# A change to a kernel

A Trainium2 kernel in Tile for eight cores. Each change is traced through the code before it is run; then its result is given, and at the end why.

## The inputs

From the reference program:

~~~python
D_MODEL = 1024
BATCH = 1
SEQ = 512
DEPTH = 1
EPS = 1e-6
CONV_WIDTH = D_MODEL
CONV_K = 3
GDN_HEADS = 8
GDN_DK = 128
GDN_DV = 128
GDN_CONV_K = 4
GDN_CHUNK = 64
GDN_QK = GDN_HEADS * GDN_DK
GDN_VW = GDN_HEADS * GDN_DV
D_FF = 256 * ((8 * D_MODEL // 3 + 255) // 256)
FFN_CONV_K = 3
IN_SPLITS = (CONV_WIDTH, CONV_WIDTH, CONV_WIDTH, GDN_QK, GDN_QK, GDN_VW, GDN_VW, GDN_HEADS, GDN_HEADS, D_MODEL, D_MODEL)
IN_WIDTH = sum(IN_SPLITS)
kernel_name = "hybrid_shortconv_gdn_gated_merge_convffn"
_drawn_inputs = setup_float32
def setup_float32(seed: int = 0) -> dict:
    key = jax.random.key(0)
    ks = jax.random.split(key, 16)
    f32 = jnp.float32
    nrm = lambda k, shape, scale: jax.random.normal(k, shape, f32) * scale
    x = jax.random.normal(ks[0], (BATCH, SEQ, D_MODEL), f32)
    norm_mix_g = 1.0 + nrm(ks[1], (DEPTH, D_MODEL), 0.02)
    w_in = nrm(ks[2], (DEPTH, D_MODEL, IN_WIDTH), D_MODEL ** -0.5)
    conv_a_w = nrm(ks[3], (DEPTH, CONV_K, CONV_WIDTH), CONV_K ** -0.5)
    gdn_conv_w = nrm(ks[4], (DEPTH, GDN_CONV_K, 2 * GDN_QK + GDN_VW), GDN_CONV_K ** -0.5)
    gdn_A_log = jnp.log(jax.random.uniform(ks[5], (DEPTH, GDN_HEADS), f32, 1.0, 16.0))
    dt = jnp.exp(jax.random.uniform(ks[6], (DEPTH, GDN_HEADS), f32, np.log(1e-3), np.log(1e-1)))
    gdn_dt_bias = dt + jnp.log(-jnp.expm1(-dt))
    gdn_norm_g = 1.0 + nrm(ks[7], (DEPTH, GDN_DV), 0.02)
    w_a_out = nrm(ks[8], (DEPTH, CONV_WIDTH, D_MODEL), CONV_WIDTH ** -0.5)
    w_b_out = nrm(ks[9], (DEPTH, GDN_VW, D_MODEL), GDN_VW ** -0.5)
    w_o = nrm(ks[10], (DEPTH, D_MODEL, D_MODEL), D_MODEL ** -0.5)
    norm_ffn_g = 1.0 + nrm(ks[11], (DEPTH, D_MODEL), 0.02)
    w_up = nrm(ks[12], (DEPTH, D_MODEL, 2 * D_FF), D_MODEL ** -0.5)
    ffn_conv_w = nrm(ks[13], (DEPTH, FFN_CONV_K, 2 * D_FF), FFN_CONV_K ** -0.5)
    w_down = nrm(ks[14], (DEPTH, D_FF, D_MODEL), D_FF ** -0.5)
    norm_final_g = 1.0 + nrm(ks[15], (D_MODEL,), 0.02)
    return {"x": x, "norm_mix_g": norm_mix_g, "w_in": w_in, "conv_a_w": conv_a_w,
            "gdn_conv_w": gdn_conv_w, "gdn_A_log": gdn_A_log, "gdn_dt_bias": gdn_dt_bias,
            "gdn_norm_g": gdn_norm_g, "w_a_out": w_a_out, "w_b_out": w_b_out, "w_o": w_o,
            "norm_ffn_g": norm_ffn_g, "w_up": w_up, "ffn_conv_w": ffn_conv_w, "w_down": w_down,
            "norm_final_g": norm_final_g}
def setup_float32(seed=0):
    import zlib
    import numpy as np
    out = dict(_drawn_inputs(seed))
    spreads = {}
    factors = {'gdn_norm_g': 8.0, 'norm_ffn_g': 4.185, 'norm_final_g': 2.856}
    for name, (base, spread) in spreads.items():
        noise = np.random.default_rng([zlib.crc32(name.encode()), seed]).standard_normal(out[name].shape)
        drawn = base * np.exp(spread * noise) if base else spread * noise
        out[name] = __import__('jax').numpy.asarray(drawn.astype(out[name].dtype))
    for name, factor in factors.items():
        out[name] = (out[name] * factor).astype(out[name].dtype)
    return out
def setup_inputs():
    return {k: jnp.asarray(v).astype(jnp.bfloat16) for k, v in setup_float32(0).items()}
~~~

## The kernel

This version passes the check below.

~~~python
import concourse.tile as tile
import concourse.bass as bass
from concourse import mybir
from concourse.libnrt import PhysicalAddress
from concourse.replica_groups import get_dma_mask_from_physical, logical_to_physical_core_id
BF = mybir.dt.bfloat16
F32 = mybir.dt.float32
AF = mybir.ActivationFunctionType
OP = mybir.AluOpType
GROUPS = [list(range(8))]
EPS = 1e-6
FF = 352
FT = ((0, 128), (128, 128), (256, 96))
def input_shard_spec():
    return {}
def kernel(tc, ins, outs):
    nc = tc.nc
    with tc.manual_schedule():
        _body(tc, nc, ins, outs)
def _body(tc, nc, ins, outs):
    V, S, P, T, Q = nc.vector, nc.scalar, nc.gpsimd, nc.tensor, nc.sync
    mm = T.matmul
    with tc.sbuf_pool(name="sb", bufs=1) as sb, tc.psum_pool(name="ps", bufs=8) as pp:
        def st(name, shape, dt=BF):
            return sb.tile(shape, dt, name=name)
        def t2k(name, shape, dt=F32):
            return sb.tile(shape, dt, name=name, tag="t2k", bufs=13)
        def t1k(name, shape, dt=BF):
            return sb.tile(shape, dt, name=name, tag="t1k", bufs=30)
        def bank(name, dt=F32):
            return pp.tile([128, 512 if dt == F32 else 1024], dt, name=name, tag="ps")
        def after(dma, dep):
            tc.add_manual_dep(dma.ins, dep.ins.name, mybir.DependencyInfo(mybir.DependencyClass.Sync, mybir.DependencyReason.DATA), reason="pace")
        blk = lambda t, b: t[:, b * 128:(b + 1) * 128]
        f4 = lambda t: t[:].rearrange("p b s -> p (b s)")
        v8 = lambda t: t.rearrange("p (s f) -> p s f", f=64)
        def bc(m):
            return m.unsqueeze(1).to_broadcast([128, 4, 128])
        S.preload_act_table_set("natural_log_exp_and_others")
        x = ins["x"]
        xs = sb.tile([128, 4, 1024], BF, name="xs", tag="big8")
        for b in range(4):
            Q.dma_start(out=xs[:, b, :], in_=x[0, b * 128:(b + 1) * 128, :])
        prm0 = st("prm0", [8, 128])
        prm1 = st("prm1", [8, 128])
        prm2 = st("prm2", [16, 128])
        S.dma_start(out=prm0[:], in_=ins["norm_mix_g"][0].rearrange("(k p) -> k p", p=128))
        S.dma_start(out=prm1[:], in_=ins["norm_ffn_g"][0].rearrange("(k p) -> k p", p=128))
        S.dma_start(out=prm2[15:16, :], in_=ins["gdn_norm_g"][0:1, :])
        warm = t1k("warm", [128, 512])
        V.memset(warm[:], 0.0)
        ident = st("ident", [128, 128])
        P.memset(ident[:], 1.0)
        P.affine_select(ident[:], ident[:], [[-1, 128]], OP.is_equal, 0.0, base=0, channel_multiplier=1)
        onesb = st("onesb", [128, 128])
        V.memset(onesb[:], 1.0)
        epst = st("epst", [128, 1], F32)
        V.memset(epst[:], EPS)
        nhalf = st("nhalf", [128, 4], F32)
        V.memset(nhalf[:], -0.5)
        pads = {}
        for n in ("kp", "qp", "vp"):
            pads[n] = st(n, [128, 515])
            V.memset(pads[n][:, 0:3], 0.0)
        up_ = st("up_", [128, 514])
        V.memset(up_[:, 0:2], 0.0)
        pads["up_"] = up_
        pid = Q.partition_id()
        w_in = ins["w_in"][0].rearrange("(k p) c -> p k c", p=128)
        def load_w(name, col):
            t = t2k(name, [128, 8, 128], BF)
            Q.dma_start(out=t[:], in_=w_in[:, :, bass.ds(pid * 128 + col, 128)])
            return t
        wk = load_w("wk", 4096)
        wab = st("wab", [128, 8, 16])
        Q.dma_start(out=wab[:], in_=w_in[:, :, 7168:7184])
        wq = load_w("wq", 3072)
        wv = load_w("wv", 5120)
        wz = load_w("wz", 6144)
        wcg = load_w("wcg", 1024)
        wxv = load_w("wxv", 2048)
        wbg = load_w("wbg", 0)
        wg = st("wg", [128, 8, 256])
        Q.dma_start(out=wg[:], in_=w_in[:, :, bass.ds(pid * 256 + 7184, 256)])
        pidp = P.partition_id()
        prm3 = st("prm3", [6, FF])
        gcw = ins["gdn_conv_w"][0].rearrange("t (g c) -> t g c", c=1024)
        P.dma_start(out=prm2[0:12, :], in_=gcw[:, :, bass.ds(pidp * 128, 128)])
        P.dma_start(out=prm2[12:15, :], in_=ins["conv_a_w"][0][:, bass.ds(pidp * 128, 128)])
        alog = st("alog", [128, 1])
        dtb = st("dtb", [128, 1])
        P.dma_start(out=dtb[:], in_=ins["gdn_dt_bias"][0, bass.ds(pidp, 1)].partition_broadcast(128))
        P.dma_start(out=alog[:], in_=ins["gdn_A_log"][0, bass.ds(pidp, 1)].partition_broadcast(128))
        every = st("every", [128, 8, 512])
        def mask(name, inside, outside, *conds):
            t = st(name, [128, 128])
            P.memset(t[:], inside)
            for size, base, up in conds:
                sg = 1 if up else -1
                P.affine_select(t[:], t[:], [[-sg * size, 128 // size], [0, size]] if size > 1 else [[-sg, 128]], OP.is_ge, outside, base=-sg * base, channel_multiplier=sg)
            return t[:]
        tri = mask("tri", 1.0, 0.0, (1, 0, False))
        posm = mask("posm", 0.0, 1e30, (1, 1, True))
        negm = mask("negm", 0.0, -1e30, (1, 0, False))
        m1 = mask("m1", 1.0, 0.0, (2, 1, False), (1, 1, True))
        xrow = st("xrow", [128, 1, 1024])
        def load_sq(name, key):
            ts = []
            src = ins[key][0].rearrange("(k p) c -> p k c", p=128)
            for h in range(4):
                t = sb.tile([128, 2, 1024], BF, name=f"{name}{h}", tag="wbig", bufs=15)
                Q.dma_start(out=t[:], in_=src[:, 2 * h:2 * h + 2, :])
                ts += [t[:, 0, :], t[:, 1, :]]
            return ts
        wa = load_sq("wa", "w_a_out")
        wb = load_sq("wb", "w_b_out")
        wo = load_sq("wo", "w_o")
        wu = st("wu", [128, 8, 2 * FF])
        gfin = st("gfin", [128, 256])
        def load_wu(i, h, dep):
            wup = ins["w_up"][0].rearrange("(k p) c -> p k c", p=128)
            after(Q.dma_start(out=wu[:, 4 * h:4 * h + 4, i * FF:(i + 1) * FF], in_=wup[:, 4 * h:4 * h + 4, bass.ds(pid * FF + i * 2816, FF)]), dep)
        wd = {}
        wdn = ins["w_down"][0].rearrange("(r f) c -> f r c", f=FF)
        wd_list = [(t, h, a) for t in range(3) for h in range(4) for a in range(2)]
        wd_tile = {}
        def load_wd(cnt, dep=None, pair=True):
            while cnt > 0:
                t, h, a = wd_list.pop(0)
                o, n = FT[t]
                if a == 0:
                    wd_tile[t, h] = sb.tile([128, 2, 1024], BF, name=f"wd{t}_{h}", tag="wbig", bufs=15)
                w_ = wd_tile[t, h]
                e_ = a + 1
                if a == 0 and pair and cnt >= 2:
                    wd_list.pop(0)
                    e_ = 2
                d = Q.dma_start(out=w_[0:n, a:e_], in_=wdn[o:o + n, 2 * h + a:2 * h + e_, :])
                if dep is not None:
                    after(d, dep)
                for c in range(a, e_):
                    wd[t, 2 * h + c] = w_[0:n, c, :]
                cnt -= e_ - a
        load_wd(3)
        pw = bank("pw")
        def warm_pe(n):
            for _ in range(n):
                mm(pw[:], warm[:, 0:128], warm[:], start=True, stop=True)
        warm_pe(4)
        prmT0 = st("prmT0", [128, 8], F32)
        xT = sb.tile([128, 4, 8, 128], BF, name="xT", tag="bigx")
        ss = st("ss", [128, 4], F32)
        r = st("r", [128, 4], F32)
        rhi = st("rhi", [128, 4])
        rlo = st("rlo", [128, 4])
        junk = st("junk", [128, 1024])
        prmT2 = st("prmT2", [128, 16], F32)
        dg = st("dg", [128, 12, 128])
        KT, QT, VT, CT = (1, 4, 7, 10), (0, 3, 6, 9), (2, 5, 8, 11), (12, 13, 14)
        junk3 = st("junk3", [128, 1024])
        V.scalar_tensor_tensor(junk3[:], xs[:, 0, :], 1.0 / 1024, xs[:, 0, :], OP.mult, OP.mult, accum_out=ss[:, 0:1])
        for b in range(1, 4):
            S.activation(junk[:], xs[:, b, :], AF.Square, scale=1.0 / 32, accum_out=ss[:, b:b + 1])
        S.activation(r[:], ss[:], AF.Ln, bias=epst[:])
        S.activation(r[:], r[:], AF.Exp, scale=-0.5)
        eA = st("eA", [128, 1], F32)
        S.activation(eA[:], alog[:], AF.Exp)
        for b in range(4):
            pth = []
            for hf in range(2):
                if b >= 2 or hf == 0:
                    pt = bank(f"ptx{b}{hf}", BF)
                pth.append(pt)
                for k in range(4 * hf, 4 * hf + 4):
                    T.transpose(pt[:, k * 128:(k + 1) * 128], xs[:, b, k * 128:(k + 1) * 128], ident[:])
            if b == 0:
                p0 = bank("pt0", BF)
                T.transpose(p0[:, 0:8], prm0[:], ident[0:8, 0:8])
                V.tensor_copy(prmT0[:], p0[:, 0:8])
            for hf in range(2):
                k0 = 4 * hf
                if b == 3 and hf == 0:
                    V.tensor_copy(rhi[:], r[:])
                    V.tensor_tensor(rlo[:], r[:], rhi[:], OP.subtract)
                if b == 3 and hf == 1:
                    for k in range(4, 8):
                        S.mul(xT[:, b, k, :], pth[1][:, k * 128:(k + 1) * 128], prmT0[:, k:k + 1])
                else:
                    V.tensor_tensor(xT[:, b, k0:k0 + 4, :], pth[hf][:, k0 * 128:(k0 + 4) * 128].rearrange("p (k s) -> p k s", s=128), prmT0[:, k0:k0 + 4].unsqueeze(2).to_broadcast([128, 4, 128]), OP.mult)
            if b == 1:
                p2 = bank("pt2", BF)
                T.transpose(p2[:, 0:16], prm2[0:16, :], ident[0:16, 0:16])
                V.tensor_copy(prmT2[:], p2[:, 0:16])
        for a in KT:
            P.tensor_scalar(dg[:, a, :], ident[:], prmT2[:, a:a + 1], None, OP.mult)
        I4 = t1k("I4", [128, 4, 128])
        P.tensor_copy(I4[:], bc(ident[:]))
        m2 = mask("m2", 1.0, 0.0, (8, 7, False), (2, 2, True))
        m8 = mask("m8", 1.0, 0.0, (32, 31, False), (8, 8, True))
        m32 = mask("m32", 1.0, 0.0, (32, 32, True))
        pk = bank("pk")
        pab = bank("pab")
        pabv = pab[:, 0:64].rearrange("p (b c) -> p b c", c=16)
        prb = bank("prb")
        for b in range(4):
            if b == 3:
                for n in range(4):
                    mm(blk(prb, n), rhi[:, n:n + 1].to_broadcast([128, 128]), ident[:], start=True, stop=False)
                    mm(blk(prb, n), rlo[:, n:n + 1].to_broadcast([128, 128]), ident[:], start=False, stop=True)
            def k_mm():
                for k in range(8):
                    mm(blk(pk, b), wk[:, k, :], xT[:, b, k, :], start=(k == 0), stop=(k == 7))
            if b < 3:
                k_mm()
            for k in range(8):
                mm(pabv[:, b, :], xT[:, b, k, :], wab[:, k, :], start=(k == 0), stop=(k == 7))
            if b == 3:
                k_mm()
        rbc = st("rbc", [128, 512], F32)
        S.copy(rbc[:], prb[:])
        def scaled(dst, ps):
            V.tensor_tensor(pads[dst][:, 3:], ps[:], rbc[:], OP.mult)
        dtf = st("dtf", [128, 1], F32)
        V.tensor_copy(dtf[:], dtb[:])
        pidv = V.partition_id()
        ab = st("ab", [128, 2, 4], F32)
        for h in range(2):
            V.tensor_tensor(ab[:, h, :].unsqueeze(2), pabv[:, :, bass.ds(pidv + 8 * h, 1)], r[:].unsqueeze(2), OP.mult)
        za = st("za", [128, 4], F32)
        V.tensor_scalar(za[:], ab[:, 0, :], dtf[:], None, OP.add)
        scaled("kp", pk)
        aba = st("aba", [128, 4], F32)
        ea = st("ea", [128, 4], F32)
        la = st("la", [128, 4], F32)
        eb = st("eb", [128, 4], F32)
        S.activation(aba[:], za[:], AF.Abs)
        S.activation(ea[:], aba[:], AF.Exp, scale=-1.0)
        S.activation(eb[:], ab[:, 1, :], AF.Exp, scale=-1.0)
        S.activation(la[:], ea[:], AF.Ln, bias=1.0)
        S.preload_act_table_set("exp_and_others")
        for a in VT:
            V.tensor_scalar(dg[:, a, :], ident[:], prmT2[:, a:a + 1], None, OP.mult)
        sp = st("sp", [128, 4], F32)
        V.scalar_tensor_tensor(sp[:], za[:], 0.0, la[:], OP.max, OP.add)
        g = st("g", [128, 4], F32)
        V.tensor_scalar(g[:], sp[:], eA[:], -1.0, OP.mult, OP.mult)
        ghi = st("ghi", [128, 4])
        glo = st("glo", [128, 4])
        V.tensor_copy(ghi[:], g[:])
        V.tensor_tensor(glo[:], g[:], ghi[:], OP.subtract)
        beta = st("beta", [128, 4], F32)
        V.tensor_scalar(eb[:], eb[:], 1.0, None, OP.add)
        V.reciprocal(beta[:], eb[:])
        r2 = t2k("r2", [128, 512])
        P.tensor_tensor(r2[:], rbc[:], rbc[:], OP.mult)
        P.tensor_copy(xrow[:], xs[:, bass.ds(pidp // 2, 1), :])
        rcv = st("rcv", [128, 8, 64])
        rcg = st("rcg", [128, 8, 2, 64])
        orc = st("orc", [128, 8, 64])
        rb2 = st("rb2", [128, 8, 64])
        arc = [st(f"ar{t}", [128, 8, 64]) for t in range(3)]
        hT = sb.tile([128, 8, 8, 64], BF, name="hT", tag="big8")
        shared = [rcv[:], rcg[:], orc[:], hT[:], rb2[:]] + [a[:] for a in arc] + [every[:]]
        with tc.collective(replica_groups=GROUPS, shared_outs=shared, sems=16) as cc:
            _main(locals())
class _NS:
    pass
def _main(env):
    e = _NS()
    e.__dict__.update(env)
    tc, nc, cc, bank, st, t1k, t2k, mm, blk, v8, f4, bc, load_wd = e.tc, e.nc, e.cc, e.bank, e.st, e.t1k, e.t2k, e.mm, e.blk, e.v8, e.f4, e.bc, e.load_wd
    V, S, P, T, Q = nc.vector, nc.scalar, nc.gpsimd, nc.tensor, nc.sync
    ident, onesb, rbc, r, r2, pads, dg, xT = e.ident, e.onesb, e.rbc, e.r, e.r2, e.pads, e.dg, e.xT
    rcv, rcg, orc, hT, rb2, arc, every = e.rcv, e.rcg, e.orc, e.hT, e.rb2, e.arc, e.every
    sems = list(cc.sems)
    def exchange(out, in_, **kw):
        s = sems.pop(0)
        inc = cc.remote_dma_broadcast_einops(out, in_, remote_sem=s, **kw)
        cc.wait_inc(s, inc, acquire=[out])
    A2A = "R p S f -> S p R f"
    box = {}
    def lazy(name, dt=F32):
        def f():
            if name not in box:
                box[name] = bank(name, dt)
            return box[name]
        return f
    pend = []
    def flush():
        while pend:
            pend.pop(0)()
    def proj_units(w, c0, psn, done):
        def u(k):
            def f():
                mm(lazy(psn)()[:], w[:, k, c0:c0 + 128], xT[:, :, k, :], start=(k == 0), stop=(k == 7))
                if k == 7:
                    pend.append(done)
            return f
        return [u(k) for k in range(8)]
    qT = st("qT", [128, 512])
    qsq = t1k("qsq", [128, 512])
    qd = st("qd", [128, 512])
    vs = st("vs", [128, 4, 128])
    vb = st("vb", [128, 4, 128])
    zs = st("zs", [128, 4, 128])
    e2 = st("e2", [128, 4], F32)
    AT = st("AT", [128, 4, 128])
    kT = st("kT", [128, 512])
    DT = st("DT", [128, 4, 128])
    eGbc = st("eGbc", [128, 512])
    kbg = st("kbg", [128, 4, 128])
    kdec = st("kdec", [128, 4, 128])
    rkb = st("rkb", [128, 4], F32)
    kgs = st("kgs", [128, 4], F32)
    eG = st("eG", [128, 12], F32)
    pay = st("pay", [128, 8, 64])
    payg = st("payg", [128, 8, 2, 64])
    cg2 = t2k("cg2", [128, 512])
    bgt = t1k("bgt", [128, 512])
    prmT1 = st("prmT1", [128, 8], F32)
    prmT1h = st("prmT1h", [128, 8], F32)
    ident2 = st("ident2", [128, 64])
    sel4 = st("sel4", [4, 128])
    gf4 = st("gf4", [4, 256])
    prmT3 = st("prmT3", [128, 18], F32)
    cqs = [t1k(f"cq{j}", [128, 512]) for j in range(4)]
    def q_tap(j):
        def f():
            S.mul(cqs[j][:], pads["qp"][:, j:j + 512], e.prmT2[:, 3 * j:3 * j + 1])
            if j in (1, 3):
                P.tensor_tensor(cqs[j][:], cqs[j][:], cqs[j - 1][:], OP.add)
            if j == 3:
                P.tensor_tensor(cqs[3][:], cqs[3][:], cqs[1][:], OP.add)
        return f
    def q_silu():
        S.activation(qT[:], cqs[3][:], AF.Silu)
        P.tensor_tensor(qd[:], qT[:], eGbc[:], OP.mult)
    def qsq_op():
        V.tensor_tensor(qsq[:], qT[:], qT[:], OP.mult)
    def vs_op():
        S.activation(f4(vs), box["cv"][:], AF.Silu)
        for n in range(4):
            P.tensor_scalar(vb[:, n, :], vs[:, n, :], rkb[:, n:n + 1], None, OP.mult)
    def zs_op():
        for n in range(4):
            S.activation(zs[:, n, :], blk(box["pz"], n), AF.Silu, scale=r[:, n:n + 1])
    def v_unit(b):
        def f():
            for j, a in enumerate(e.VT):
                mm(blk(lazy("cv")(), b), pads["vp"][:, j + b * 128:j + b * 128 + 128], dg[:, a, :], start=(j == 0), stop=(j == 3))
        return f
    def z_unit(b, hf):
        def f():
            for k in range(4 * hf, 4 * hf + 4):
                mm(blk(lazy("pz")(), b), xT[:, b, k, :], e.wz[:, k, :], start=(k == 0), stop=(k == 7))
        return f
    def kn_unit():
        pkn = box["pkn"] = bank("pkn", BF)
        for b in range(4):
            T.transpose(blk(pkn, b), blk(kT, b), ident[:])
    def kn_kbg():
        for b in range(4):
            V.tensor_scalar(kbg[:, b, :], blk(box["pkn"], b), kgs[:, b:b + 1], None, OP.mult)
    def kn_kdec():
        for b in range(4):
            V.tensor_scalar(kdec[:, b, :], blk(box["pkn"], b), eG[:, 8 + b:9 + b], None, OP.mult)
    def qq_unit():
        psq = bank("psq")
        for b in range(4):
            mm(psq[:, b:b + 1], blk(qsq, b), onesb[:, 0:1], start=True, stop=True)
        V.tensor_scalar(e2[:], psq[:, 0:4], EPS, EPS * 128.0, OP.add, OP.mult)
    def kq_unit():
        pkq = bank("pkq")
        for b in range(4):
            mm(blk(pkq, b), blk(kT, b), blk(qT, b), start=True, stop=True)
        V.tensor_tensor(f4(AT), pkq[:], f4(DT), OP.mult)
    def cg_done():
        V.tensor_tensor(cg2[:], box["pcg"][:], r2[:], OP.mult)
    ca = [t1k(f"ca{j}", [128, 512]) for j in range(3)]
    def xv_done():
        V.tensor_tensor(e.up_[:, 2:], box["pxv"][:], cg2[:], OP.mult)
    def ca_mul(j):
        return lambda: S.mul(ca[j][:], e.up_[:, j:j + 512], e.prmT2[:, 12 + j:13 + j])
    def ca_add(j):
        V.tensor_tensor(ca[j][:], ca[j][:], ca[j - 1][:], OP.add)
    def bg_done():
        V.tensor_tensor(bgt[:], box["pbg"][:], rbc[:], OP.mult)
        box["pay"] = V.tensor_tensor(pay[:], v8(ca[2][:]), v8(bgt[:]), OP.mult)
    def g_done(i):
        def f():
            gx = t2k(f"gx{i}", [128, 512])
            V.tensor_tensor(gx[:], box[f"pg{i}"][:], rbc[:], OP.mult)
            box["th"] = S.activation(payg[:, :, i, :], v8(gx[:]), AF.Tanh, scale=0.5)
        return f
    def send_gates():
        exchange(rcg[:].rearrange("p r a f -> p r (a f)"), payg[:].rearrange("p s a f -> p s (a f)"), rearrange=A2A)
        e.load_wu(0, 1, box["th"])
        e.load_wu(1, 0, box["th"])
        e.load_wu(1, 1, box["th"])
        load_wd(1)
    def misc_unit():
        pt = bank("pt3", BF)
        for j in range(2):
            T.transpose(pt[:, 6 * j:6 * j + 6], blk(e.prm3, j), ident[0:6, 0:6])
        T.transpose(pt[:, 64:72], e.prm1[:], ident[0:8, 0:8])
        pf = bank("pt4")
        for h in range(2):
            i = 3 * (1 - h)
            mm(pf[h * 64:h * 64 + 64, 0:3], e.prm3[:, 256:320], ident[0:6, i:i + 3], start=True, stop=True, tile_position=(0, h * 64))
        for h in range(4):
            i = 3 * (1 - h % 2)
            mm(pf[h * 32:h * 32 + 32, 3:6], e.prm3[:, 320:352], ident[0:6, i:i + 3], start=True, stop=True, tile_position=(0, h * 32))
        def done():
            V.tensor_copy(prmT3[:, 0:12], pt[:, 0:12])
            V.tensor_copy(prmT3[:, 12:18], pf[:, 0:6])
            V.tensor_copy(prmT1[:], pt[:, 64:72])
            P.tensor_scalar(prmT1h[:], prmT1[:], 0.5, None, OP.mult)
            P.memset(every[:], 0.0)
        pend.append(done)
    first = []
    def mix_mm(ps, w, rhs, ms, ks, start, stop):
        for m in ms:
            for k in ks:
                i = mm(ps[:, (m % 4) * 64:(m % 4 + 1) * 64], w[k][:, m * 128:(m + 1) * 128], rhs(k), start=(start and k == ks[0] and m == ms[0]), stop=(stop and k == ks[-1] and m == ms[-1]))
                first.append(i)
    K8 = list(range(8))
    v42 = lambda t: t.rearrange("p (r t f) -> p r t f", t=2, f=64)
    t1 = t2k("t1", [128, 512])
    def ya_unit(h, j):
        def f():
            ps = lazy(f"pya{h}")()
            m = 4 * h + j
            for k in K8:
                mm(ps[:, j * 64:(j + 1) * 64], e.wa[k][:, m * 128:(m + 1) * 128], rcv[:, k, :], start=(k == 0), stop=(k == 7))
            if j == 3:
                box[f"ya{h}"] = ps
        return f
    def fl(f):
        def g():
            flush()
            f()
        return g
    units = []
    units += proj_units(e.wq, 0, "pq", lambda: e.scaled("qp", box["pq"]))
    units += proj_units(e.wv, 0, "pv", lambda: e.scaled("vp", box["pv"]))
    units += proj_units(e.wcg, 0, "pcg", cg_done)
    units += [kn_unit]
    units += [v_unit(b) for b in range(4)]
    units += proj_units(e.wxv, 0, "pxv", xv_done)
    units += [z_unit(b, h) for b in range(4) for h in range(2)]
    units += proj_units(e.wbg, 0, "pbg", bg_done)
    units += proj_units(e.wg, 0, "pg0", g_done(0))
    units += proj_units(e.wg, 128, "pg1", g_done(1))
    units += [misc_unit]
    units += [ya_unit(h, j) for h in range(2) for j in range(4)]
    units = units[::-1]
    def fill(n):
        while n > 0 and units:
            units.pop()()
            n -= 1
    fill(4)
    pck = bank("pck")
    for j, a in enumerate(e.KT):
        mm(pck[:], dg[:, a, :], pads["kp"][:, j:j + 512], start=(j == 0), stop=(j == 3))
    thk = t1k("thk", [128, 512])
    S.activation(thk[:], pck[:], AF.Tanh, scale=0.5)
    V.scalar_tensor_tensor(kT[:], thk[:], 1.0, pck[:], OP.add, OP.mult)
    fill(2)
    ghi, glo = e.ghi, e.glo
    pG = bank("pG")
    for i, gg in enumerate((ghi, glo)):
        mm(pG[:, 0:4], e.tri, gg[:], start=(i == 0), stop=(i == 1))
    for i, gg in enumerate((ghi, glo)):
        mm(pG[:, 4:8], onesb[:], gg[:], start=(i == 0), stop=(i == 1))
    pGb = bank("pGb")
    for b in range(4):
        for i, gg in enumerate((ghi, glo)):
            mm(blk(pGb, b), gg[:, b:b + 1].to_broadcast([128, 128]), e.tri, start=(i == 0), stop=(i == 1))
    G = st("G", [128, 8], F32)
    V.tensor_copy(G[:], pG[:, 0:8])
    dd = t2k("dd", [128, 4, 128])
    dt_ = t2k("dt_", [128, 4, 128])
    pGbv = pGb[:].rearrange("p (b s) -> p b s", b=4)
    gd = st("gd", [128, 4], F32)
    ksq = t1k("ksq", [128, 512])
    for b in range(4):
        V.scalar_tensor_tensor(dd[:, b, :], pGbv[:, b, :], G[:, b:b + 1], e.posm, OP.subtract, OP.max)
        if b == 1:
            V.tensor_tensor(ksq[:], kT[:], kT[:], OP.mult)
    V.tensor_tensor(gd[:], G[:, 4:8], G[:, 0:4], OP.subtract)
    D = t1k("D", [128, 4, 128])
    S.activation(D[:], dd[:], AF.Exp, scale=-1.0)
    S.activation(eGbc[:], pGb[:], AF.Exp)
    S.activation(eG[:, 0:8], G[:], AF.Exp)
    S.activation(eG[:, 8:12], gd[:], AF.Exp)
    fill(3)
    pkk = bank("pkk")
    for b in range(4):
        mm(blk(pkk, b), blk(kT, b), blk(kT, b), start=True, stop=True)
    fill(2)
    pss = bank("pss")
    for b in range(4):
        mm(pss[:, b:b + 1], ksq[:, b * 128:(b + 1) * 128], onesb[:, 0:1], start=True, stop=True)
    sse = st("sse", [128, 4], F32)
    V.tensor_scalar(sse[:], pss[:, 0:4], 4.0 * EPS, None, OP.add)
    rk2 = st("rk2", [128, 4], F32)
    V.reciprocal(rk2[:], sse[:])
    rk = st("rk", [128, 4], F32)
    cneg = st("cneg", [128, 4], F32)
    V.scalar_tensor_tensor(cneg[:], rk2[:], -1.0, e.beta[:], OP.mult, OP.mult)
    L = t1k("L", [128, 4, 128])
    for b in range(4):
        V.scalar_tensor_tensor(L[:, b, :], blk(pkk, b), cneg[:, b:b + 1], D[:, b, :], OP.mult, OP.mult)
    Lf = [t1k(f"Lf{a}", [128, 4, 128]) for a in range(4)]
    V.tensor_tensor(Lf[0][:], L[:], bc(e.m1), OP.mult)
    P.tensor_tensor(rk[:], sse[:], e.nhalf[:], OP.pow)
    P.tensor_tensor(Lf[2][:], L[:], bc(e.m8), OP.mult)
    P.tensor_tensor(Lf[3][:], L[:], bc(e.m32), OP.mult)
    flush()
    fill(9)
    I4 = e.I4
    pV = bank("pV")
    mm(pV[:], ident[:], f4(I4), start=True, stop=False)
    for b in range(4):
        mm(blk(pV, b), Lf[0][:, b, :], ident[:], start=False, stop=(b == 3))
    Vm = t1k("Vm0", [128, 4, 128])
    S.copy(f4(Vm), pV[:])
    V.tensor_tensor(Lf[1][:], L[:], bc(e.m2), OP.mult)
    Tm = t1k("Tm0", [128, 4, 128])
    V.tensor_tensor(Tm[:], Lf[0][:], I4[:], OP.add)
    flush()
    def small():
        V.scalar_tensor_tensor(kgs[:], cneg[:], -1.0, eG[:, 0:4], OP.mult, OP.mult)
        V.tensor_tensor(rkb[:], rk[:], e.beta[:], OP.mult)
    def dt_part(b0):
        def f():
            for b in (b0, b0 + 1):
                V.scalar_tensor_tensor(dt_[:, b, :], pGbv[:, b, :], G[:, b:b + 1], e.negm, OP.subtract, OP.min)
        return f
    def dt_exp():
        S.activation(DT[:], dt_[:], AF.Exp)
        S.preload_act_table_set("silu_and_others")
    def prm_dma():
        P.tensor_scalar(ident2[:], ident[:, bass.ds((e.pidp % 2) * 64, 64)], 2.0, None, OP.mult)
        P.memset(sel4[:], 1.0)
        P.affine_select(sel4[:], sel4[:], [[1, 128]], OP.is_ge, 0.0, base=0, channel_multiplier=-32)
        P.affine_select(sel4[:], sel4[:], [[-1, 128]], OP.is_ge, 0.0, base=31, channel_multiplier=32)
        P.dma_start(out=gf4[:], in_=e.ins["norm_final_g"].rearrange("(h c) -> h c", h=4))
        fcw = e.ins["ffn_conv_w"][0]
        for i in range(2):
            P.dma_start(out=e.prm3[3 * i:3 * i + 3, :], in_=fcw[:, bass.ds(e.pidp * FF + i * 2816, FF)])
    side_v = {"K0": [small, dt_part(0)], "Y0": [dt_part(2)], "V1": [], "K1": [kn_kbg], "Y1": [kn_kdec], "V2": [], "K2": [flush], "Y2": [qsq_op], "V3": []}
    side_s = {"V0": [q_tap(0)], "N0": [q_tap(1)], "Z0": [dt_exp], "T0": [], "N1": [q_tap(2)], "Z1": [q_tap(3)], "T1": [vs_op], "N2": [q_silu], "Z2": [ca_mul(0), ca_mul(1), ca_mul(2)]}
    def side(key):
        for t in (side_s, side_v):
            for f in t.get(key, ()):
                f()
    side("V0")
    for rd in range(3):
        Lo = Lf[rd + 1]
        fill(4 if rd == 1 else 3)
        pK = bank(f"pK{rd}")
        pN = bank(f"pN{rd}")
        for b in range(4):
            mm(blk(pK, b), Lo[:, b, :], Vm[:, b, :], start=True, stop=True)
        for b in range(4):
            mm(blk(pN, b), Vm[:, b, :], Lo[:, b, :], start=True, stop=True)
        K_ = t1k(f"K{rd}", [128, 4, 128])
        N_ = t1k(f"N{rd}", [128, 4, 128])
        V.tensor_copy(f4(K_), pK[:])
        side(f"K{rd}")
        S.copy(f4(N_), pN[:])
        side(f"N{rd}")
        fill(3)
        pY = bank(f"pY{rd}")
        pZ = bank(f"pZ{rd}")
        mm(pZ[:], ident[:], f4(I4), start=True, stop=False)
        for b in range(4):
            mm(blk(pY, b), K_[:, b, :], Tm[:, b, :], start=True, stop=True)
        for b in range(4):
            mm(blk(pZ, b), N_[:, b, :], K_[:, b, :], start=False, stop=(b == 3))
        Y_ = t1k(f"Y{rd}", [128, 4, 128])
        Z_ = t1k(f"Z{rd}", [128, 4, 128])
        V.tensor_tensor(f4(Y_), pY[:], f4(Tm), OP.add)
        side(f"Y{rd}")
        S.copy(f4(Z_), pZ[:])
        side(f"Z{rd}")
        fill(3)
        pV = bank(f"pVn{rd}")
        for b in range(4):
            mm(blk(pV, b), Y_[:, b, :], Z_[:, b, :], start=True, stop=True)
        Vm = t1k(f"Vm{rd + 1}", [128, 4, 128])
        V.tensor_copy(f4(Vm), pV[:])
        if rd < 2:
            pT = bank(f"pTn{rd}")
            for b in range(4):
                mm(blk(pT, b), Z_[:, b, :], Y_[:, b, :], start=True, stop=True)
            Tm = t1k(f"Tm{rd + 1}", [128, 4, 128])
            S.copy(f4(Tm), pT[:])
            side(f"T{rd}")
        flush()
        if rd == 0:
            prm_dma()
    qq_unit()
    kq_unit()
    fill(2)
    pW = bank("pW")
    for b in range(4):
        mm(blk(pW, b), Vm[:, b, :], kbg[:, b, :], start=True, stop=True)
    pU = bank("pU")
    for b in range(4):
        mm(blk(pU, b), Vm[:, b, :], vb[:, b, :], start=True, stop=True)
    W_ = t1k("W_", [128, 4, 128])
    S.copy(f4(W_), pW[:])
    zs_op()
    U_ = t1k("U_", [128, 4, 128])
    V.tensor_copy(f4(U_), pU[:])
    fill(3)
    pS = bank("pS0")
    mm(pS[:, 0:128], kdec[:, 0, :], U_[:, 0, :], start=True, stop=True)
    pM = bank("pM")
    for n in (1, 2):
        mm(blk(pM, n), W_[:, n, :], kdec[:, n, :], start=True, stop=True)
    pR = bank("pR")
    for b in range(4):
        mm(blk(pR, b), W_[:, b, :], AT[:, b, :], start=True, stop=True)
    Sst = [None, t1k("S1", [128, 128])]
    V.tensor_copy(Sst[1][:], pS[:, 0:128])
    MT = t1k("MT", [128, 4, 128])
    for n in (1, 2):
        V.scalar_tensor_tensor(MT[:, n, :], ident[:], eG[:, 4 + n:5 + n], blk(pM, n), OP.mult, OP.subtract)
    RT = t1k("RT", [128, 512])
    V.tensor_tensor(RT[:], qd[:], pR[:], OP.subtract)
    ca_add(1)
    oT = t1k("oT", [128, 512])
    of = t1k("of", [128, 4, 128])
    so = st("so", [128, 4], F32)
    fo = st("fo", [128, 4], F32)
    junk2 = st("junk2", [128, 128])
    def o_block(b):
        pO = bank(f"pO{b}")
        mm(pO[:, 0:128], AT[:, b, :], U_[:, b, :], start=True, stop=(b == 0))
        if b > 0:
            mm(pO[:, 0:128], blk(RT, b), Sst[b][:], start=False, stop=True)
        S.activation(junk2[:], pO[:, 0:128], AF.Square, scale=128.0 ** -0.5, accum_out=so[:, b:b + 1])
        P.tensor_tensor(fo[:, b:b + 1], so[:, b:b + 1], e2[:, b:b + 1], OP.add)
        P.tensor_tensor(fo[:, b:b + 1], fo[:, b:b + 1], e.nhalf[:, 0:1], OP.pow)
        return pO
    def o_fin(b, pO):
        V.scalar_tensor_tensor(of[:, b, :], pO[:, 0:128], fo[:, b:b + 1], zs[:, b, :], OP.mult, OP.mult)
    fill(1)
    prev = o_block(0)
    for n in (1, 2):
        fill(2)
        pS = bank(f"pS{n}")
        mm(pS[:, 0:128], kdec[:, n, :], U_[:, n, :], start=True, stop=False)
        mm(pS[:, 0:128], MT[:, n, :], Sst[n][:], start=False, stop=True)
        s_ = t1k(f"S{n + 1}", [128, 128])
        V.tensor_copy(s_[:], pS[:, 0:128])
        Sst.append(s_)
        o_fin(n - 1, prev)
        if n == 1:
            ca_add(2)
        if n == 2:
            flush()
        fill(2)
        prev = o_block(n)
    fill(1)
    nxt = o_block(3)
    exchange(rcv[:], pay[:], rearrange=A2A)
    e.load_wu(0, 0, box["pay"])
    o_fin(2, prev)
    poT = bank("poT", BF)
    fill(5)
    flush()
    for b in range(3):
        T.transpose(blk(poT, b), of[:, b, :], ident[:])
    o_fin(3, nxt)
    fill(1)
    flush()
    T.transpose(blk(poT, 3), of[:, 3, :], ident[:])
    oc = V.tensor_scalar(oT[:], poT[:, 0:512], e.prmT2[:, 15:16], None, OP.mult)
    exchange(orc[:], v8(oT[:]), rearrange=A2A)
    load_wd(1, oc)
    send_gates()
    fill(1)
    flush()
    fill(1000)
    pend.clear()
    wu = e.wu
    t2 = t2k("t2", [128, 512])
    mix = t1k("mix", [128, 8, 64])
    mixf = mix[:].rearrange("p k f -> p (k f)")
    for h in range(2):
        c = slice(h * 256, h * 256 + 256)
        pyb = bank(f"pyb{h}")
        mix_mm(pyb, e.wb, lambda k: orc[:, k, :], range(4 * h, 4 * h + 4), K8, True, True)
        V.scalar_tensor_tensor(v42(t1[:, c]), rcg[:, 2 * h:2 * h + 2], 1.0, v42(box[f"ya{h}"][:, 0:256]), OP.add, OP.mult)
        V.scalar_tensor_tensor(v42(t2[:, c]), rcg[:, 4 + 2 * h:6 + 2 * h], 1.0, v42(pyb[:, 0:256]), OP.add, OP.mult)
        V.tensor_tensor(mixf[:, c], t2[:, c], t1[:, c], OP.add)
    po = [bank(f"po{h}") for h in range(4)]
    for h in range(4):
        for k in (2 * h, 2 * h + 1):
            mm(po[h][:, (k % 4) * 64:(k % 4 + 1) * 64], e.xrow[:, 0, k * 128:(k + 1) * 128], ident2[:], start=(k == 2 * h), stop=False)
    for h in range(4):
        mix_mm(po[h], e.wo, lambda k: mix[:, k, :], range(2 * h, 2 * h + 2), K8[0:4], False, False)
    x1b = st("x1b", [128, 8, 64])
    hx = t1k("hx", [128, 8, 64])
    sq1 = t1k("sq1", [128, 8, 64])
    S.preload_act_table_set("natural_log_exp_and_others")
    def send_k(a, b):
        exchange(hT[:, a:b], hx[:, a:b], repeat="R p k f -> S p k R f")
    for h in range(4):
        mix_mm(po[h], e.wo, lambda k: mix[:, k, :], range(2 * h, 2 * h + 2), K8[4:8], False, True)
        k2 = slice(2 * h, 2 * h + 2)
        src = po[h][:, (h % 2) * 128:(h % 2) * 128 + 128].rearrange("p (k f) -> p k f", f=64)
        V.tensor_tensor(hx[:, k2], src, prmT1h[:, k2].unsqueeze(2).to_broadcast([128, 2, 64]), OP.mult)
        if h == 0:
            send_k(0, 1)
            send_k(1, 2)
        elif h < 3:
            send_k(2 * h, 2 * h + 2)
        S.activation(sq1[:, k2], src, AF.Square, scale=0.5 / 32)
    for h in range(4):
        k2 = slice(2 * h, 2 * h + 2)
        V.tensor_scalar(x1b[:, k2], po[h][:, (h % 2) * 128:(h % 2) * 128 + 128].rearrange("p (k f) -> p k f", f=64), 0.5, None, OP.mult)
    pw = bank("pw2")
    def warm_pe(n):
        for _ in range(n):
            mm(pw[:], e.junk[:, 0:128], e.junk[:, 0:512], start=True, stop=True)
    pgf = bank("pgf")
    mm(pgf[:, 0:256], sel4[:], gf4[:], start=True, stop=True)
    warm_pe(2)
    pn = bank("pn")
    for k in range(8):
        mm(pn[:, 0:64], onesb[:], sq1[:, k, :], start=(k == 0), stop=(k == 7))
    rn = st("rn", [128, 64], F32)
    rnb = st("rnb", [128, 64])
    S.activation(rn[:], pn[:, 0:64], AF.Ln, bias=e.epst[:])
    xi = S.activation(rnb[:], rn[:], AF.Exp, scale=-0.5)
    exchange(rb2[:], rnb[:], repeat="R p f -> S p R f")
    send_k(6, 8)
    S.copy(e.gfin[:], pgf[:, 0:256])
    S.preload_act_table_set("silu_and_others")
    load_wd(11, xi)
    rb2f = rb2[:].rearrange("p r f -> p (r f)")
    hv = lambda k: hT[:, k].rearrange("p r f -> p (r f)")
    cw = lambda i, t, j: prmT3[:, 6 * t + 3 * i + j:6 * t + 3 * i + j + 1]
    cwA = lambda j: prmT3[:, 12 + j:13 + j]
    cwB = lambda j: prmT3[:, 15 + j:16 + j]
    def up_mm(ps, i, t, ks, src):
        o, n = FT[t]
        for k in ks:
            mm(ps[0:n, :], wu[:, k, i * FF + o:i * FF + o + n], src(k), start=(k == 0), stop=(k == 7))
    XT = [(i, t) for t in range(2) for i in range(2)]
    Y0, Y1, Y2, SG, E_ = {}, {}, {}, {}, {}
    def raw_scale(q):
        i, t = XT[q]
        n = FT[t][1]
        E_[q] = t1k(f"e{i}{t}", [128, 512])
        V.tensor_tensor(E_[q][0:n, :], pu[q][0:n, :], rb2f[0:n, :], OP.mult)
        Y0[q] = t1k(f"y0_{q}", [128, 512])
        Y1[q] = t1k(f"y1_{q}", [128, 512])
        Y2[q] = t1k(f"y2_{q}", [128, 512])
        P.tensor_scalar(Y2[q][0:n, 2:], E_[q][0:n, 0:510], cw(i, t, 0)[0:n], None, OP.mult)
    def raw_y0(q):
        i, t = XT[q]
        n = FT[t][1]
        S.mul(Y0[q][0:n, :], E_[q][0:n, :], cw(i, t, 2)[0:n])
    def raw_y1(q):
        i, t = XT[q]
        n = FT[t][1]
        S.mul(Y1[q][0:n, 1:], E_[q][0:n, 0:511], cw(i, t, 1)[0:n])
    def raw_join(q):
        i, t = XT[q]
        n = FT[t][1]
        y = Y0[q]
        V.tensor_tensor(y[0:n, 2:], y[0:n, 2:], Y2[q][0:n, 2:], OP.add)
        V.tensor_tensor(y[0:n, 1:], y[0:n, 1:], Y1[q][0:n, 1:], OP.add)
    def taps0(q):
        i, t = XT[q]
        n = FT[t][1]
        Y0[q] = t1k(f"y0_{q}", [128, 512])
        S.mul(Y0[q][0:n, :], pu[q][0:n, :], cw(i, t, 2)[0:n])
    def taps12(q):
        i, t = XT[q]
        n = FT[t][1]
        y = Y0[q]
        V.scalar_tensor_tensor(y[0:n, 1:], pu[q][0:n, 0:511], cw(i, t, 1)[0:n], y[0:n, 1:], OP.mult, OP.add)
        V.scalar_tensor_tensor(y[0:n, 2:], pu[q][0:n, 0:510], cw(i, t, 0)[0:n], y[0:n, 2:], OP.mult, OP.add)
    def gate(t):
        n = FT[t][1]
        SG[t] = t1k(f"sg{t}", [128, 512])
        S.activation(SG[t][0:n, :], Y0[2 * t][0:n, :], AF.Silu)
    def act_out(t):
        n = FT[t][1]
        ac = t1k(f"ac{t}", [128, 512])
        op = V.tensor_tensor(ac[0:n, :], SG[t][0:n, :], Y0[2 * t + 1][0:n, :], OP.mult)
        exchange(arc[t][0:n], v8(ac[0:n, :]), rearrange=A2A)
        return op
    combf = st("combf", [128, 4, 32], F32)
    P.memset(combf[:], 0.0)
    for a in range(4):
        P.affine_select(combf[:], combf[:], [[0, 4], [-1, 32]], OP.not_equal, 1.0, base=-32 * a, channel_multiplier=1)
    zero2 = st("zero2", [128, 2])
    P.memset(zero2[:], 0.0)
    hTs = e.sb.tile([128, 8, 8, 64], BF, name="hTs", tag="bigx")
    hvs = lambda k: hTs[:, k].rearrange("p r f -> p (r f)")
    def pre(eng, k):
        eng.tensor_tensor(hvs(k), hv(k), rb2f, OP.mult)
    pu = {}
    pu[0], pu[1] = bank("pu0"), bank("pu1")
    pd = [bank("pdA"), bank("pdB")]
    for a in range(4):
        for i in range(2):
            if a > 0:
                up_mm(pu[i], i, 0, K8[2 * a:2 * a + 2], hv)
        if a == 0:
            for k in range(2):
                for i in range(2):
                    up_mm(pu[i], i, 0, [k], hv)
            for c in range(2):
                for j in range(2):
                    for h in range(4):
                        mm(pd[c][h * 32:h * 32 + 32, j * 128:j * 128 + 128], x1b[:, 2 * h + j, c * 32:c * 32 + 32], ident[:], start=(j == 0), stop=False, tile_position=(0, h * 32))
    for k in (6, 7):
        pre(P, k)
    for k in range(4):
        pre(V, k)
    raw_scale(0)
    for k in (4, 5):
        pre(V, k)
    raw_scale(1)
    for q in range(2, 4):
        pu[q] = bank(f"pu{q}")
        up_mm(pu[q], XT[q][0], XT[q][1], K8, hvs)
    puA, puB = bank("puA"), bank("puB")
    for k in range(8):
        for h in range(2):
            c0 = (1 - h) * FF + 256
            mm(puA[h * 64:h * 64 + 64, :], wu[:, k, c0:c0 + 64], hvs(k), start=(k == 0), stop=(k == 7), tile_position=(0, h * 64))
    for h in range(2):
        mm(puB[h * 32:h * 32 + 32, 0:2], ident[:, 0:32], zero2[:], start=True, stop=True, tile_position=(0, h * 32))
    for k in range(8):
        for h in range(4):
            c0 = (1 - h % 2) * FF + 320
            rhs = hvs(k)[:, 0:256] if h < 2 else hvs(k)[:, 254:512]
            mm(puB[h * 32:h * 32 + 32, 2:258] if h < 2 else puB[h * 32:h * 32 + 32, 0:258], wu[:, k, c0:c0 + 32], rhs, start=(k == 0), stop=(k == 7), tile_position=(0, h * 32))
    raw_y0(0)
    raw_y1(0)
    raw_y0(1)
    taps0(2)
    raw_y1(1)
    raw_join(0)
    gate(0)
    taps12(2)
    raw_join(1)
    load_wd(4, act_out(0))
    taps0(3)
    gate(1)
    taps12(3)
    load_wd(4, act_out(1))
    YA, SGA = t1k("YA", [128, 512]), t1k("SGA", [128, 512])
    YB, SGB = t1k("YB", [128, 256]), t1k("SGB", [128, 256])
    ac2 = t1k("ac2", [128, 512])
    S.mul(YA[:], puA[:], cwA(2))
    V.scalar_tensor_tensor(YA[:, 1:], puA[:, 0:511], cwA(1), YA[:, 1:], OP.mult, OP.add)
    V.scalar_tensor_tensor(YA[:, 2:], puA[:, 0:510], cwA(0), YA[:, 2:], OP.mult, OP.add)
    S.mul(YB[:], puB[:, 2:258], cwB(2))
    S.activation(SGA[0:64, :], YA[64:128, :], AF.Silu)
    V.scalar_tensor_tensor(YB[:], puB[:, 1:257], cwB(1), YB[:], OP.mult, OP.add)
    V.scalar_tensor_tensor(YB[:], puB[:, 0:256], cwB(0), YB[:], OP.mult, OP.add)
    S.activation(SGB[0:32, :], YB[32:64, :], AF.Silu)
    S.activation(SGB[64:96, :], YB[96:128, :], AF.Silu)
    V.tensor_tensor(ac2[0:64, :], SGA[0:64, :], YA[0:64, :], OP.mult)
    V.tensor_tensor(ac2[64:96, 0:256], SGB[0:32, :], YB[0:32, :], OP.mult)
    V.tensor_tensor(ac2[64:96, 256:512], SGB[64:96, :], YB[64:96, :], OP.mult)
    exchange(arc[2][0:96], v8(ac2[0:96, :]), rearrange=A2A)
    S.preload_act_table_set("natural_log_exp_and_others")
    def down(t, R, c):
        o, n = FT[t]
        for h in range(4):
            mm(pd[c][h * 32:h * 32 + 32, 0:256], arc[t][0:n, R, c * 32:c * 32 + 32], e.wd[t, R][:, h * 256:h * 256 + 256], start=False, stop=(t == 2 and R == 7), tile_position=(0, h * 32))
    for t in range(2):
        for R in range(8):
            for c in range(2):
                down(t, R, c)
    sf = st("sf", [128, 2], F32)
    rf = st("rf", [128, 2], F32)
    xg = t2k("xg", [128, 512])
    fin = t1k("fin", [128, 512])
    def sumsq(c):
        S.activation(e.junk[:, 0:256], pd[c][:, 0:256], AF.Square, scale=1.0 / 32, accum_out=sf[:, c:c + 1])
        V.tensor_tensor(xg[:, c * 256:c * 256 + 256], pd[c][:, 0:256], e.gfin[:], OP.mult)
    def norm(c):
        cs = slice(c * 256, c * 256 + 256)
        psf = bank(f"psf{c}")
        mm(psf[:, 0:1], combf[:].rearrange("p a b -> p (a b)"), sf[:, c:c + 1], start=True, stop=True)
        S.activation(rf[:, c:c + 1], psf[:, 0:1], AF.Ln, bias=e.epst[:])
        S.activation(rf[:, c:c + 1], rf[:, c:c + 1], AF.Exp, scale=-0.5)
        V.tensor_scalar(fin[:, cs], xg[:, cs], rf[:, c:c + 1], None, OP.mult)
    for R in range(8):
        down(2, R, 0)
    sumsq(0)
    for R in range(5):
        down(2, R, 1)
    norm(0)
    for R in range(5, 8):
        down(2, R, 1)
    sumsq(1)
    norm(1)
    pieces = [(slice(h * 64, h * 64 + 64), slice(c * 256, c * 256 + 256)) for c in range(2) for h in range(2)]
    fs = [sems.pop(0) for _ in pieces]
    for arm in tc.SwitchCoreId([mybir.EngineType.Pool]):
        rank = arm.logical % 8
        phys0 = logical_to_physical_core_id(arm.logical - rank, arm.node_id_4, trn_type="TRN2")
        own = logical_to_physical_core_id(arm.logical, arm.node_id_4, trn_type="TRN2")
        pa = PhysicalAddress.from_phys(phys0, node_id=arm.node_id_4)
        for f, (ps_, cs_) in zip(fs, pieces):
            cc.remote_dma(every[ps_, rank, cs_], fin[ps_, cs_], remote_sem=f, pid=pa.pnc, routing_id=pa.rid, dma_engine_mask=get_dma_mask_from_physical(own, phys0))
        if rank == 0:
            tot = 0
            for q in range(8):
                pq = logical_to_physical_core_id(arm.logical + q, arm.node_id_4, trn_type="TRN2")
                tot += bin(get_dma_mask_from_physical(pq, phys0)).count("1")
            for f, (ps_, cs_) in zip(fs, pieces):
                cc.wait_inc(f, tot, acquire=[every[ps_, :, cs_]])
    ov = e.outs[0][0].rearrange("(r c s) (h f) -> c h s r f", c=2, s=32, h=4)
    for a in range(8):
        c, h = divmod(a, 4)
        (Q if a % 2 == 0 else S).dma_start(out=ov[c][h], in_=every[h * 32:h * 32 + 32, :, c * 256:c * 256 + 256])
~~~

## The check

Each version is built for the chip and then run in the instruction-level simulator with its race detector on. The run must end, and the outputs must be finite and agree with the reference within bounds. A version can fail by a data race, a semaphore race, a deadlock, NaN or inf, wrong values, a read of memory that it has not written, or a refusal by the build. The simulator fills memory that was never written with NaN and refuses most reads of bytes that still belong to an earlier tile. Tile gives a tile its slot at its first write; tiles of one tag take their slots in the order in which the code first writes them, while other ready work may be reordered; a deadlock over slots is found when the kernel is built.

## Change 1, to the kernel above

~~~diff
--- before.py
+++ after.py
@@ -42,11 +42,9 @@
         for b in range(4):
             Q.dma_start(out=xs[:, b, :], in_=x[0, b * 128:(b + 1) * 128, :])
         prm0 = st("prm0", [8, 128])
-        prm1 = st("prm1", [8, 128])
-        prm2 = st("prm2", [16, 128])
+        prm1 = st("prm1", [9, 128])
         S.dma_start(out=prm0[:], in_=ins["norm_mix_g"][0].rearrange("(k p) -> k p", p=128))
-        S.dma_start(out=prm1[:], in_=ins["norm_ffn_g"][0].rearrange("(k p) -> k p", p=128))
-        S.dma_start(out=prm2[15:16, :], in_=ins["gdn_norm_g"][0:1, :])
+        S.dma_start(out=prm1[0:8, :], in_=ins["norm_ffn_g"][0].rearrange("(k p) -> k p", p=128))
         warm = t1k("warm", [128, 512])
         V.memset(warm[:], 0.0)
         ident = st("ident", [128, 128])
@@ -76,6 +74,7 @@
         Q.dma_start(out=wab[:], in_=w_in[:, :, 7168:7184])
         wq = load_w("wq", 3072)
         wv = load_w("wv", 5120)
+        Q.dma_start(out=prm1[8:9, :], in_=ins["gdn_norm_g"][0:1, :])
         wz = load_w("wz", 6144)
         wcg = load_w("wcg", 1024)
         wxv = load_w("wxv", 2048)
@@ -83,6 +82,7 @@
         wg = st("wg", [128, 8, 256])
         Q.dma_start(out=wg[:], in_=w_in[:, :, bass.ds(pid * 256 + 7184, 256)])
         pidp = P.partition_id()
+        prm2 = st("prm2", [15, 128])
         prm3 = st("prm3", [6, FF])
         gcw = ins["gdn_conv_w"][0].rearrange("t (g c) -> t g c", c=1024)
         P.dma_start(out=prm2[0:12, :], in_=gcw[:, :, bass.ds(pidp * 128, 128)])
@@ -154,7 +154,7 @@
         rhi = st("rhi", [128, 4])
         rlo = st("rlo", [128, 4])
         junk = st("junk", [128, 1024])
-        prmT2 = st("prmT2", [128, 16], F32)
+        prmT2 = st("prmT2", [128, 15], F32)
         dg = st("dg", [128, 12, 128])
         KT, QT, VT, CT = (1, 4, 7, 10), (0, 3, 6, 9), (2, 5, 8, 11), (12, 13, 14)
         junk3 = st("junk3", [128, 1024])
@@ -189,8 +189,8 @@
                     V.tensor_tensor(xT[:, b, k0:k0 + 4, :], pth[hf][:, k0 * 128:(k0 + 4) * 128].rearrange("p (k s) -> p k s", s=128), prmT0[:, k0:k0 + 4].unsqueeze(2).to_broadcast([128, 4, 128]), OP.mult)
             if b == 1:
                 p2 = bank("pt2", BF)
-                T.transpose(p2[:, 0:16], prm2[0:16, :], ident[0:16, 0:16])
-                V.tensor_copy(prmT2[:], p2[:, 0:16])
+                T.transpose(p2[:, 0:15], prm2[:], ident[0:15, 0:15])
+                V.tensor_copy(prmT2[:], p2[:, 0:15])
         for a in KT:
             P.tensor_scalar(dg[:, a, :], ident[:], prmT2[:, a:a + 1], None, OP.mult)
         I4 = t1k("I4", [128, 4, 128])
@@ -317,7 +317,7 @@
     payg = st("payg", [128, 8, 2, 64])
     cg2 = t2k("cg2", [128, 512])
     bgt = t1k("bgt", [128, 512])
-    prmT1 = st("prmT1", [128, 8], F32)
+    prmT1 = st("prmT1", [128, 9], F32)
     prmT1h = st("prmT1h", [128, 8], F32)
     ident2 = st("ident2", [128, 64])
     sel4 = st("sel4", [4, 128])
@@ -400,21 +400,10 @@
         load_wd(1)
     def misc_unit():
         pt = bank("pt3", BF)
-        for j in range(2):
-            T.transpose(pt[:, 6 * j:6 * j + 6], blk(e.prm3, j), ident[0:6, 0:6])
-        T.transpose(pt[:, 64:72], e.prm1[:], ident[0:8, 0:8])
-        pf = bank("pt4")
-        for h in range(2):
-            i = 3 * (1 - h)
-            mm(pf[h * 64:h * 64 + 64, 0:3], e.prm3[:, 256:320], ident[0:6, i:i + 3], start=True, stop=True, tile_position=(0, h * 64))
-        for h in range(4):
-            i = 3 * (1 - h % 2)
-            mm(pf[h * 32:h * 32 + 32, 3:6], e.prm3[:, 320:352], ident[0:6, i:i + 3], start=True, stop=True, tile_position=(0, h * 32))
+        T.transpose(pt[:, 0:9], e.prm1[:], ident[0:9, 0:9])
         def done():
-            V.tensor_copy(prmT3[:, 0:12], pt[:, 0:12])
-            V.tensor_copy(prmT3[:, 12:18], pf[:, 0:6])
-            V.tensor_copy(prmT1[:], pt[:, 64:72])
-            P.tensor_scalar(prmT1h[:], prmT1[:], 0.5, None, OP.mult)
+            V.tensor_copy(prmT1[:], pt[:, 0:9])
+            P.tensor_scalar(prmT1h[:], prmT1[:, 0:8], 0.5, None, OP.mult)
             P.memset(every[:], 0.0)
         pend.append(done)
     first = []
@@ -679,7 +668,7 @@
     fill(1)
     flush()
     T.transpose(blk(poT, 3), of[:, 3, :], ident[:])
-    oc = V.tensor_scalar(oT[:], poT[:, 0:512], e.prmT2[:, 15:16], None, OP.mult)
+    oc = V.tensor_scalar(oT[:], poT[:, 0:512], prmT1[:, 8:9], None, OP.mult)
     exchange(orc[:], v8(oT[:]), rearrange=A2A)
     load_wd(1, oc)
     send_gates()
@@ -730,7 +719,17 @@
             mm(pw[:], e.junk[:, 0:128], e.junk[:, 0:512], start=True, stop=True)
     pgf = bank("pgf")
     mm(pgf[:, 0:256], sel4[:], gf4[:], start=True, stop=True)
-    warm_pe(2)
+    pf = bank("pt4")
+    for j in range(2):
+        mm(pf[:, 6 * j:6 * j + 6], blk(e.prm3, j), ident[0:6, 0:6], start=True, stop=True)
+    for h in range(2):
+        i = 3 * (1 - h)
+        mm(pf[h * 64:h * 64 + 64, 12:15], e.prm3[:, 256:320], ident[0:6, i:i + 3], start=True, stop=True, tile_position=(0, h * 64))
+    for h in range(4):
+        i = 3 * (1 - h % 2)
+        mm(pf[h * 32:h * 32 + 32, 15:18], e.prm3[:, 320:352], ident[0:6, i:i + 3], start=True, stop=True, tile_position=(0, h * 32))
+    warm_pe(1)
+    V.tensor_copy(prmT3[:], pf[:, 0:18])
     pn = bank("pn")
     for k in range(8):
         mm(pn[:, 0:64], onesb[:], sq1[:, k, :], start=(k == 0), stop=(k == 7))
~~~

### Trace

1. The hunks, in the diff's order.
 - `prm1` grows from [8,128] to [9,128]. The S queue loads rows 0:8. The `gdn_norm_g` load into `prm2[15:16]` is removed.
 - The Q queue gains a load of `gdn_norm_g` into `prm1[8:9, :]`, between `wv` and `wz`.
 - `prm2` is declared later, as [15,128], and is filled only by the two P loads.
 - `prmT2` shrinks from 16 to 15 columns.
 - The `pt2` transpose and its copy go from 16 columns to 15.
 - `prmT1` grows from 8 columns to 9.
 - `misc_unit` keeps only one transpose, `pt[:, 0:9]`. The prm3 work leaves it, and `done` now copies nine columns to `prmT1`.
 - `oc` scales by `prmT1[:, 8:9]` in place of `prmT2[:, 15:16]`.
 - The prm3 work becomes plain matmuls into bank `pt4` after `pgf`. `warm_pe(2)` becomes `warm_pe(1)`, and a V copy fills `prmT3`.

2. `prm2` and its rows. `prm2[0:12, :]` gets `gcw`, which is 4 taps by 3 groups, so 12 rows. `prm2[12:15, :]` gets three `conv_a_w` rows. That covers all 15 rows before `T.transpose(p2[:, 0:15], prm2[:], ident[0:15, 0:15])`, and both loads stand earlier in the code. Does any reader still want column 15 of `prmT2`? KT, QT and VT stop at 11; `q_tap` reads `3 * j` up to 9; `ca_mul` reads `12 + j` up to 14. The only reader of 15 was `oc`, which has moved. Closed.

3. Odd transpose counts. The Trainium skill's PSUM page says a 2-byte transpose writes pairs as 4-byte words and pairs a last lone slot with zero. For 15 columns, slot 15 of `p2` becomes zero; for 9 columns, slot 9 of `pt` becomes zero. The copies read `p2[:, 0:15]` and `pt[:, 0:9]`, which do not reach those slots. Both outputs start at column 0, so each pair is an aligned word and lands where it is addressed. The half-word that is lost holds nothing. Closed on values.

4. `prm1` rows. Rows 0:8 come from S and row 8 from Q; the bytes are disjoint, and both loads are traced before `misc_unit` reads `e.prm1[:]`. The operand starts at partition 0 with 9 rows, matching `ident[0:9, 0:9]`. DMA may write one partition at 8. Closed.

5. `prmT1` has a moved read, in `oc`. Its writer is `V.tensor_copy(prmT1[:], pt[:, 0:9])`, inside `done`, which is appended to `pend` only when `misc_unit` runs and executed only by a later `flush`. Does that happen before `oc` is traced? The units must be counted.
 - q, v and cg projections: 8 each, 24.
 - `kn_unit`: 25. Four `v_unit`: 29.
 - xv: 37. Eight `z_unit`: 45.
 - bg: 53. g0: 61. g1: 69.
 - `misc_unit` is therefore the 70th, and the eight `ya_unit` are 71 to 78.
 `units = units[::-1]` with `units.pop()` takes them in this order.

6. The fills before `oc`, with running totals.
 - `fill(4)` 4; `fill(2)` 6; `fill(3)` 9; `fill(2)` 11; `fill(9)` 20.
 - rd 0: three threes, 29. rd 1: 4, 3, 3, giving 39. rd 2: three threes, 48.
 - `fill(2)` after `kq_unit` 50; `fill(3)` after `U_` 53; `fill(1)` before `o_block(0)` 54.
 - n = 1: 2 and 2, 58. n = 2: 2 and 2, 62.
 - `fill(1)` before `nxt` 63; `fill(5)` after `poT` 68; `fill(1)` after `o_fin(3, nxt)` 69.
 The count can be checked against other lines: `bg_done` becomes pending at 53 and is flushed in `if n == 2`, before `exchange(rcv[:], pay[:]...)`. The last g1 matmul is unit 69, and the `flush()` just before `blk(poT, 3)` runs `g_done(1)`, so `send_gates` has `box["th"]` complete. The arithmetic fits.

7. So when `oc = V.tensor_scalar(oT[:], poT[:, 0:512], prmT1[:, 8:9], None, OP.mult)` is reached, 69 units have run and `misc_unit` has not. The following lines are `exchange(orc...)`, `load_wd(1, oc)`, `send_gates()`, then `fill(1)`, which is the 70th unit, and `flush()`, which executes `done`. The first write of `prmT1` is therefore traced after the read. Could some other line fill `prmT1` earlier? The name occurs only in its `st` line, in `done`, in the hx multiply's source `prmT1h`, and in `oc`. None writes column 8 earlier.

8. Could scheduling turn the order round? Dependencies are derived from the order of the code: a read followed by a write of the same tile is a write-after-read, which holds the write behind the read. V also issues `oc` ahead of the copy. Nothing can make the norm gains arrive first. Moreover a tile gets its slot at its first write, and `prmT1` has none at that point, so the read is of a tile that nothing has written. The old `prmT2[:, 15:16]` was copied long before, at `b == 1` of the transpose loop.

9. The remaining places, briefly. In the tail, `e.prm3` is filled by `prm_dma` at the end of round 0, before the new matmuls. `pf[:, 0:6]` and `pf[:, 6:12]` cover 128 partitions from `blk(e.prm3, j)`. `12:15` is filled in two 64-partition halves and `15:18` in four 32-partition blocks, so all 18 columns are written. Each matmul is a whole group with `start=True, stop=True`; the PSUM page says that clearing the bits leaves the data, so earlier columns stay. The products are by an identity, so values are exact in fp32, and `prmT3` keeps its old column meaning.

10. Banks there: `po0` to `po3`, `pw2`, `pgf`, `pt4` and `pn` make eight, equal to `bufs=8`. The `po` readers, including the `x1b` scaling, are traced before `pgf`, and `pt4` is released by the V copy. `pu0` can then take freed slots. No cycle shows. `prmT3` is first read in `raw_scale(0)`, well after its copy. Removing one warm matmul takes no wait with it.

11. Weighing. The tail relocation and the odd transposes close. The certain fault is the read in `oc` of `prmT1[:, 8:9]`, one unit before `misc_unit` is popped. It holds on every schedule and on every core, since the counts are fixed in Python. If the read were let through, the NaN fill would go through `oT` into `orc`; but the first thing met is the read of unwritten bytes itself. The forecast is a failure by a read of memory never written.

Verdict before the run: it reads memory that it has not written, or goes out of bounds (chance of passing: 3 in 100).

### Result

The version read memory that it had not written, or went out of bounds.

~~~text
concourse.bass_interp.WorkerFailure: Worker process crashed during simulation: 1 (exit code 1), 2 (exit code 1), 3 (exit code 1), 4 (exit code 1), 5 (exit code 1), 6 (exit code 1), 7 (exit code 1), 8 (exit code 1)
Worker 1 raised RuntimeError: Attempt to read data for sbuf tensor prmT1_453 (id: 110) accessed memory that's uninitialized
(The other workers' errors are in this exception's `raised`, and on stderr.)
~~~

## Why change 1 failed

Another version passed the same check. Against the failing version:

~~~diff
--- before.py
+++ after.py
@@ -439,8 +439,8 @@
     units += [z_unit(b, h) for b in range(4) for h in range(2)]
     units += proj_units(e.wbg, 0, "pbg", bg_done)
     units += proj_units(e.wg, 0, "pg0", g_done(0))
+    units += [misc_unit]
     units += proj_units(e.wg, 128, "pg1", g_done(1))
-    units += [misc_unit]
     units += [ya_unit(h, j) for h in range(2) for j in range(4)]
     units = units[::-1]
     def fill(n):
@@ -660,7 +660,7 @@
     e.load_wu(0, 0, box["pay"])
     o_fin(2, prev)
     poT = bank("poT", BF)
-    fill(5)
+    fill(6)
     flush()
     for b in range(3):
         T.transpose(blk(poT, b), of[:, b, :], ident[:])
~~~

The code and the message decide the case: a tile read before anything writes it. `oc = V.tensor_scalar(oT[:], poT[:, 0:512], prmT1[:, 8:9], None, OP.mult)` now takes its gain from `prmT1`. The only writer of that tile is `V.tensor_copy(prmT1[:], pt[:, 0:9])`, inside `done`, which `misc_unit` queues in `pend`.

The units ahead are 24 (q, v, cg), 1, 4, 8, 8, 8 and 16, so `misc_unit` is the 70th. The fills before `oc` total 69; the 70th pop is the `fill(1)` after `send_gates()`. The copy thus follows the read in program order on V, and the message names `prmT1_453` as uninitialized.

Hunk 1 of the repair makes `misc_unit` the 62nd unit. The flush before the first three `poT` transposes then runs `done`, ahead of `oc`. With misc moved, the last g1 matmul becomes the 70th unit. Hunk 2's `fill(6)` brings the total to 70, so the flush before `blk(poT, 3)` still runs `g_done(1)` before `send_gates`. That is a cure: the gain is written before its read.

On a chip, not run, `oc` would multiply by whatever bytes lie in that SBUF slot, and the wrong `oT` would go out through `orc`; the program order in the code settles that harm.

The trace in hindsight. The forecast was right, by the real cause. Steps 5 to 7 decided it: `misc_unit` is unit 70, and the fills before `oc` recount to 69 (20 before the rounds, 28 in them, 21 after). The result settles the read in `oc`. The odd transposes of step 3 and the moved matmuls of steps 9 and 10 also stand in the version that passed, so the check found no fault in them. No step rested on left-out lines. Step 11's NaN path through `orc` was never reached, since the read itself was refused. No second fault was named.

To carry over. When an operand moves to a tile filled by a queued unit, count the units ahead of that unit against the fills and flushes before the new read. When the unit is moved earlier, recount whatever it pushes back, here the last g1 matmul.
